# A change to a kernel

A Trainium2 kernel in Tile. Each change is traced through the code before it is run; then its result is given, and at the end why.

## The inputs

From the reference program:

~~~python
D_MODEL = 1024
BATCH = 1
SEQ = 4096
DEPTH = 1
MIX_WIDTH = D_MODEL
CONV_WIDTH = MIX_WIDTH // 2
ATTN_HEADS = 8
HEAD_DIM = (MIX_WIDTH - CONV_WIDTH) // ATTN_HEADS
ATTN_WIDTH = ATTN_HEADS * HEAD_DIM
CONV_K = 3
DILATED_CONFIGS = ((128, 1), (512, 4), (2048, 16))
Q_BLOCK = 128
NUM_BUCKETS = 32
MAX_DISTANCE = 1024
EPS = 1e-6
NEG = -1e30
kernel_name = "hybrid_shortconv_dilated_attn_block"
_drawn_inputs = setup_inputs
def setup_inputs(seed: int = 0) -> dict:
    key = jax.random.key(seed)
    ks = jax.random.split(key, 9)
    proj_cols = 4 * CONV_WIDTH + 4 * ATTN_WIDTH
    x = jax.random.normal(ks[0], (BATCH, SEQ, D_MODEL), jnp.float32)
    norm_w = 1.0 + 0.05 * jax.random.normal(ks[1], (D_MODEL,), jnp.float32)
    w_in = jax.random.normal(ks[2], (D_MODEL, proj_cols), jnp.float32) * D_MODEL ** -0.5
    conv_w = jax.random.normal(ks[3], (CONV_K, CONV_WIDTH), jnp.float32) * CONV_K ** -0.5
    conv_b = 0.01 * jax.random.normal(ks[4], (CONV_WIDTH,), jnp.float32)
    q_norm_w = 1.0 + 0.05 * jax.random.normal(ks[5], (HEAD_DIM,), jnp.float32)
    k_norm_w = 1.0 + 0.05 * jax.random.normal(ks[6], (HEAD_DIM,), jnp.float32)
    rel_bias = 0.5 * jax.random.normal(ks[7], (NUM_BUCKETS, ATTN_HEADS), jnp.float32)
    w_out = jax.random.normal(ks[8], (MIX_WIDTH, D_MODEL), jnp.float32) * MIX_WIDTH ** -0.5
    return {"x": x, "norm_w": norm_w, "w_in": w_in, "conv_w": conv_w, "conv_b": conv_b,
            "q_norm_w": q_norm_w, "k_norm_w": k_norm_w, "rel_bias": rel_bias, "w_out": w_out}
def setup_inputs(seed=0):
    import zlib
    import numpy as np
    out = dict(_drawn_inputs(seed))
    spreads = {}
    factors = {'conv_b': 8.0, 'q_norm_w': 8.0, 'k_norm_w': 8.0, 'rel_bias': 3.227}
    for name, (base, spread) in spreads.items():
        noise = np.random.default_rng([zlib.crc32(name.encode()), seed]).standard_normal(out[name].shape)
        drawn = base * np.exp(spread * noise) if base else spread * noise
        out[name] = __import__('jax').numpy.asarray(drawn.astype(out[name].dtype))
    for name, factor in factors.items():
        out[name] = (out[name] * factor).astype(out[name].dtype)
    return out
~~~

## The kernel

This version passes the check below. Parts that the changes do not touch are left out, as marked.

~~~python
import math
from contextlib import ExitStack
import concourse.bass as bass
import concourse.tile as tile
from concourse import mybir
from concourse._compat import with_exitstack
import concourse._compat as _compat
def _warn_once_fixed(msg, *args, **kwargs):
    kwargs.pop("level", None)
_compat.warn_once_per_call_stack = _warn_once_fixed
_compat.log.warn_once_per_call_stack = _warn_once_fixed
F32 = mybir.dt.float32
F32R = mybir.dt.float32r
F16 = mybir.dt.float16
I32 = mybir.dt.int32
AF = mybir.ActivationFunctionType
OP = mybir.AluOpType
AX = mybir.AxisListType
PSUM = bass.MemoryType.PSUM
DRAM = bass.MemoryType.DRAM
S = 4096
D = 1024
WC = 4 * D
H = 8
DH = 64
KT = D // 128
NT = S // 128
DILS = (1, 4, 16)
HALF = 64
NBK = 32
EPS = 1e-6
RW = 2 * (DH + 2)
P_SCALE = 16384.0
V_SCALE = 1024.0
QK_SCALE = 1024.0
BIG = 3.0e38
VEC = 383
def dap(t, off, dims):
    return bass.AP(tensor=t.tensor, offset=t.offset + off, ap=[list(d) for d in dims])
@with_exitstack
def tile_hybrid_block(
    ctx: ExitStack,
    tc: tile.TileContext,
    x: bass.AP,
    norm_w: bass.AP,
    w_in: bass.AP,
    conv_w: bass.AP,
    conv_b: bass.AP,
    q_norm_w: bass.AP,
    k_norm_w: bass.AP,
    rel_bias: bass.AP,
    w_out: bass.AP,
    onehot: bass.AP,
    out: bass.AP,
):
    nc = tc.nc
    ctx.enter_context(tc.manual_schedule())
    xf = x.rearrange("b s d -> (b s) d")
    of = out.rearrange("b s d -> (b s) d")
    dram = ctx.enter_context(tc.tile_pool(name="dram", bufs=1, space=DRAM))
    hT_d = [dram.tile([128, KT, 256], F32, name=f"hT{c}") for c in range(16)]
    qs_d = dram.tile([H, 128, S], F16, name="qs_d")
    ks_d = dram.tile([H, 128, S], F16, name="ks_d")
    v_d = dram.tile([S, H, 128], F16, name="v_d")
# ... lines 65 to 74 stand in the diff
    cvec = consts.tile([128, DH], F32, name="cvec")
    cw = consts.tile([128, 4, 4], F32, name="cw")
    wh = [wpool.tile([128, 512], F32R, name=f"wh{i}") for i in range(16)]
    wl = [wpool.tile([128, 512], F32R, name=f"wl{i}") for i in range(16)]
    hbh = [wpool.tile([128, KT, 256], F32R, name=f"hbh{i}") for i in range(2)]
    hbl = [wpool.tile([128, KT, 256], F32R, name=f"hbl{i}") for i in range(2)]
    def split(hi, lo, src, hi_eng, lo_eng):
        if hi_eng is nc.scalar:
            nc.scalar.activation(hi, src, AF.Copy)
        else:
# ... lines 85 to 91 stand in the diff
        got = {}
        def dma(n):
            got[n] = stage_in(pieces[n][2])
# ... lines 95 to 114 stand in the diff
        for i in range(8 * g, 8 * g + 8):
            kt, j = i // 2, i % 2
            src = w_out[kt * 128:(kt + 1) * 128, j * 512:(j + 1) * 512]
# ... lines 118 to 123 stand in the diff
    wl2 = [pa.tile([128, 512], F32R, name=f"wl2_{i}") for i in range(16)]
    vinv = pa.tile([128, 512], F32, name="vinv")
    mhalf = pa.tile([128, H], F32, name="mhalf")
    nc.vector.memset(mhalf, -0.5)
    XT = {}
    def load_x(t):
        XT[t] = pa.tile([128, D], F32, name="xt", bufs=2)
        nc.sync.dma_start(XT[t], xf[t * 128:(t + 1) * 128, :])
    load_x(0)
    nwc = pa.tile([128, KT], F32, name="nwc")
    nc.sync.dma_start(nwc, dap(norm_w, 0, [[1, 128], [128, KT]]))
# ... lines 135 to 141 stand in the diff
    ones = pa.tile([128, 128], F32R, name="ones")
    nc.vector.tensor_scalar(ones, jp, 0.0, 1.0, op0=OP.mult, op1=OP.add)
    def w_in_piece(cg, kt):
# ... lines 145 to 170 stand in the diff
        for g in range(2):
            p = ps.tile([128, 4, 128], F32, name=f"pxt{g}")
# ... lines 173 to 179 stand in the diff
            nc.gpsimd.tensor_tensor(lo[:, s], h32, hi[:, s].bitcast(F32), op=OP.subtract)
            nc.sync.dma_start(hT_d[t // 2][:, s, half], h32)
        HT[t] = (hi, lo)
    def mm(ts, j, hi_w, lo_w):
        out = [ps.tile([128, 512], F32, name=f"pd{(j + n) % 4}") for n in range(len(ts))]
        for kt in range(KT):
            for p, t in zip(out, ts):
                hi, lo = HT[t]
                nc.tensor.matmul(p, hi[:, kt, :], hi_w[kt], start=kt == 0, stop=False)
                nc.tensor.matmul(p, hi[:, kt, :], lo_w[kt], start=False, stop=False)
# ... lines 190 to 207 stand in the diff
    def stacks(t, which):
        p = ps.tile([128, H, 128], F16, name="pst", bufs=2)
        q16 = Q16.pop((t, which))
        for h in range(H):
            nc.tensor.transpose(p[:, h, :], q16[:, h, :], ident16)
        e = pa.tile([128, H, 128], F16, name="ste", bufs=2)
        nc.scalar.activation(e, p, AF.Copy)
        dst = qs_d if which == "q" else ks_d
        nc.sync.dma_start(dap(dst, t * 128, [[S, 128], [128 * S, H], [1, 128]]), e)
    def post_v(t, p):
        v16 = pa.tile([128, H, 128], F16, name="h16v")
        pv = p.rearrange("p (h d) -> p h d", h=H)
        nc.scalar.activation(v16[:, :, 0:DH], pv, AF.Copy)
        nc.vector.tensor_tensor(v16[:, :, DH:128], pv, v16[:, :, 0:DH], op=OP.subtract)
        nc.sync.dma_start(v_d[t * 128:(t + 1) * 128], v16)
    def post_z(t, p):
        th = pa.tile([128, 512], F32, name="wk", bufs=3)
        nc.scalar.activation(th, p, AF.Tanh, scale=0.5)
        sz = pa.tile([128, 512], F32, name="sz")
# ... lines 227 to 336 stand in the diff
        nc.sync.dma_start(cw[:, :, j], dap(conv_w, j * 512, [[1, 128], [128, 4]]))
    nc.sync.dma_start(cw[:, :, 3], dap(conv_b, 0, [[1, 128], [128, 4]]))
    nc.vector.tensor_scalar(cw, cw, 0.5, None, op0=OP.mult)
    HP = {}
    def load_h(n, g):
        if n < 32:
            h32 = pb.tile([128, 2, 256], F32, name="hb32", bufs=2)
            nc.sync.dma_start(h32, hT_d[n % 16][:, 2 * g:2 * g + 2])
            HP[n, g] = h32
    def split_h(n, g):
        if n < 32:
            s = slice(2 * g, 2 * g + 2)
            split(hbh[n % 2][:, s], hbl[n % 2][:, s], HP.pop((n, g)), nc.vector, nc.gpsimd)
    MB, GB = {}, {}
    bg = []
    todo = []
    def conv_tail(c, cg, m, gt):
        w = 257 if c == 15 else 256
        cc = pb.tile([128, 257], F32, name="cc")
        cy = pb.tile([128, 257], F32, name="cy", bufs=2)
        k = cw[:, cg, :]
        a = 1 if c == 0 else 0
        t0 = c * 256 - 1
        def f0():
            nc.vector.tensor_scalar(cc[:, :w], m[:, 0:w], k[:, 0:1], k[:, 3:4], op0=OP.mult, op1=OP.add)
        def f1():
            nc.vector.scalar_tensor_tensor(cc[:, :w], m[:, 1:1 + w], k[:, 1:2], cc[:, :w], op0=OP.mult, op1=OP.add)
        def f2():
            nc.vector.scalar_tensor_tensor(cc[:, :w], m[:, 2:2 + w], k[:, 2:3], cc[:, :w], op0=OP.mult, op1=OP.add)
            nc.gpsimd.tensor_tensor(cy[:, :w], cc[:, :w], gt[:, :w], op=OP.mult)
# ... lines 367 to 375 stand in the diff
            for g in range(2):
                cg = 2 * sweep + g
                m = pb.tile([128, 259], F32, name=f"mb{g}", bufs=2)
                gt = pb.tile([128, 257], F32, name=f"gb{g}", bufs=2)
                if c == 0:
                    nc.vector.memset(m[:, 0:2], 0.0)
                    nc.vector.memset(gt[:, 0:1], 0.0)
                else:
                    nc.vector.tensor_copy(m[:, 0:2], MB[g][:, 256:258])
                    nc.vector.tensor_copy(gt[:, 0:1], GB[g][:, 256:257])
                if c == 15:
                    nc.vector.memset(m[:, 258:259], 0.0)
                MB[g], GB[g] = m, gt
                cu = cs = None
                for e, j in enumerate((0, 2, 3, 1)):
                    p = ps.tile([128, 256], F32, name="pc", bufs=3)
                    for kt in range(KT):
                        wj = slice(j * 128, j * 128 + 128)
                        w_h, w_l = wh[g * 8 + kt][:, wj], wl[g * 8 + kt][:, wj]
                        nc.tensor.matmul(p, w_h, hi[:, kt, :], start=kt == 0, stop=False)
                        nc.tensor.matmul(p, w_h, lo[:, kt, :], start=False, stop=False)
                        nc.tensor.matmul(p, w_l, hi[:, kt, :], start=False, stop=kt == KT - 1)
                        if kt < KT - 1:
                            yield
                    if j == 0:
                        cu = pb.tile([128, 256], F32, name="cu")
                        nc.scalar.activation(cu, p, AF.Copy)
                    elif j == 2:
                        nc.vector.tensor_tensor(m[:, 2:258], p, cu, op=OP.mult)
                    elif j == 3:
                        ct = pb.tile([128, 256], F32, name="ct")
                        nc.scalar.activation(ct, p, AF.Tanh, scale=0.5)
                        cs = pb.tile([128, 256], F32, name="cs")
                        nc.vector.scalar_tensor_tensor(cs, ct, 1.0, p, op0=OP.add, op1=OP.mult)
                    else:
                        nc.vector.tensor_tensor(gt[:, 1:257], p, cs, op=OP.mult)
                        todo.extend(conv_tail(c, cg, m, gt))
                    if g == 0:
                        split_h(n + 1, e)
                        load_h(n + 1 + (e + 2) // 4, (e + 2) % 4)
                    yield
                if c == 15:
                    bg.extend(conv_w_tasks(1, g) if sweep == 0 else w_out_tasks(g))
    dense = conv_gen()
    state = dict(done=False, owed=0.0)
    def fill(n):
        state["owed"] += n
        while state["owed"] >= 1.0 and not state["done"]:
            state["owed"] -= 1.0
            if bg:
                bg.pop(0)()
            if todo:
                todo.pop(0)()
            try:
                next(dense)
            except StopIteration:
                state["done"] = True
    qs = [pb.tile([128, S], F16, name=f"qs{i}") for i in range(2)]
    ks = [pb.tile([128, S], F16, name=f"ks{i}") for i in range(2)]
    kx = [pb.tile([128, S], F16, name=f"kx{i}") for i in range(2)]
    bt = pb.tile([128, 3, 2, 256], F32, name="bt")
    def load_bias(pr, g):
        for i in range(2):
            nc.sync.dma_start(bt[:, g, i, :], dap(bv_d, ((2 * pr + i) * 3 + g) * 128 * VEC + 127, [[VEC - 1, 128], [1, 256]]))
    def load_stacks(pr, a, b):
        c = slice(a, b)
        for i in range(2):
            h = 2 * pr + i
            nc.sync.dma_start(qs[i][:, c], qs_d[h, :, c])
            nc.sync.dma_start(ks[i][:, c], ks_d[h, :, c])
            nc.sync.dma_start(kx[i][0:64, c], ks_d[h, 64:128, c])
            nc.sync.dma_start(kx[i][64:128, c], ks_d[h, 0:64, c])
    VR = H * 128
    def v_rows(pr, tok, dims):
        return dap(v_d, tok * VR + pr * 256, dims)
    def load_v(pr, g, grp):
        d = DILS[g]
        vt = pb.tile([128, 12, 256], F16, name="vt", bufs=2)
        if d == 16:
            r = grp * 4
            nc.sync.dma_start(vt[0:64, 0:4, :], v_rows(pr, r, [[16 * VR, 64], [VR, 4], [1, 256]]))
            nc.sync.dma_start(vt[:, 4:8, :], v_rows(pr, 16 * 64 + r, [[16 * VR, 128], [VR, 4], [1, 256]]))
            nc.sync.dma_start(vt[0:64, 8:12, :], v_rows(pr, 16 * 192 + r, [[16 * VR, 64], [VR, 4], [1, 256]]))
        elif d == 4:
            r = grp
            nc.sync.dma_start(vt[0:64, 0, :], v_rows(pr, r, [[4 * VR, 64], [1, 256]]))
            nc.sync.dma_start(vt[:, 1:8, :], v_rows(pr, 4 * 64 + r, [[4 * VR, 128], [512 * VR, 7], [1, 256]]))
            nc.sync.dma_start(vt[0:64, 8, :], v_rows(pr, 4 * 960 + r, [[4 * VR, 64], [1, 256]]))
        else:
            lo = 1 if grp == 0 else 0
            hi = 8 if grp == 3 else 9
            nc.sync.dma_start(vt[:, lo:hi, :], v_rows(pr, 128 * (8 * grp + lo) - 64, [[VR, 128], [128 * VR, hi - lo], [1, 256]]))
            if grp == 0:
                nc.sync.dma_start(vt[0:64, 0, :], v_rows(pr, 0, [[VR, 64], [1, 256]]))
            if grp == 3:
                nc.sync.dma_start(vt[0:64, 8, :], v_rows(pr, S - 64, [[VR, 64], [1, 256]]))
        return vt
    groups = [(pr, g, grp) for pr in range(4) for g in (0, 2, 1) for grp in range(4)]
    units = []
    for gi, (pr, g, grp) in enumerate(groups):
        d = DILS[g]
        for b in range(8):
            if d == 16:
                r, n, nb = grp * 4 + b // 2, b % 2, 2
                vidx = (b // 2 + 4 * n, b // 2 + 4 * n + 4)
            elif d == 4:
                r, n, nb, vidx = grp, b, 8, (b, b + 1)
            else:
                r, n, nb, vidx = 0, 8 * grp + b, 32, (b, b + 1)
            first, last = n == 0, n == nb - 1
            units.append(dict(pr=pr, g=g, d=d, grp=grp, gi=gi, b=b, r=r, q0=128 * n,
                              k0=128 * n - (0 if first else 64), kn=256 - 64 * first - 64 * last,
                              b0=64 if first else 0, vidx=vidx,
                              parts=[(0, 64 if first else 128), (64 if first else 128, 64 if last else 128)]))
    VT, OT, ST = {}, {}, {}
    def cols(d, r, a, n):
        return slice(r + d * a, r + d * (a + n - 1) + 1, d)
    def qk(u):
        U = units[u]
        if U["b"] == 0:
            OT[U["gi"]] = pb.tile([128, 8, 2, DH + 2], F32, name="ot", bufs=2)
        ot = OT[U["gi"]]
        p = ps.tile([128, 2, 256], F32, name="pS", bufs=2)
        L = pb.tile([128, 2, 256], F32, name="L", bufs=3)
        kn, b = U["kn"], U["b"]
        qc, kc = cols(U["d"], U["r"], U["q0"], 128), cols(U["d"], U["r"], U["k0"], kn)
        for i in range(2):
            nc.tensor.matmul(p[:, i, 0:kn], qs[i][:, qc], ks[i][:, kc], start=True, stop=False)
            nc.tensor.matmul(p[:, i, 0:kn], qs[i][:, qc], kx[i][:, kc], start=False, stop=True)
        for i in range(2):
            nc.vector.tensor_tensor_reduce(
                out=L[:, i, 0:kn], in0=p[:, i, 0:kn], in1=bt[:, U["g"], i, U["b0"]:U["b0"] + kn],
                scale=alpha, scalar=BIG, op0=OP.add, op1=OP.min, accum_out=ot[:, b, i, DH:DH + 1])
        for i in range(2):
            nc.scalar.activation(L[:, i, 0:kn], L[:, i, 0:kn], AF.Exp, scale=-1.0,
                                 bias=ot[:, b, i, DH:DH + 1], accum_out=ot[:, b, i, DH + 1:DH + 2])
        ST[u] = L
    def tr(u):
        U = units[u]
        L = ST[u]
        p = ps.tile([128, 2, 2, 128], F32, name="pT", bufs=2)
        hi = pb.tile([128, 2, 2, 128], F16, name="ph", bufs=2)
        lo = pb.tile([128, 2, 2, 128], F16, name="pl", bufs=2)
        for j, (c0, rows) in enumerate(U["parts"]):
            for i in range(2):
                nc.tensor.transpose(p[0:rows, j, i, :], L[:, i, c0:c0 + rows], identf)
        rr = [r for _, r in U["parts"]]
        pieces = [(128, slice(0, 2))] if rr == [128, 128] else [(rr[0], slice(0, 1)), (rr[1], slice(1, 2))]
        for rows, j in pieces:
            nc.scalar.activation(hi[0:rows, j], p[0:rows, j], AF.Copy, scale=P_SCALE)
        for rows, j in pieces:
            nc.vector.scalar_tensor_tensor(lo[0:rows, j], p[0:rows, j], P_SCALE, hi[0:rows, j],
                                           op0=OP.mult, op1=OP.subtract)
        ST[u] = (hi, lo)
    def av(u):
        U = units[u]
        hi, lo = ST.pop(u)
        vt = VT[U["gi"]]
        p = ps.tile([128, 2, DH], F32, name="pO")
        for i in range(2):
            seq = []
            for j, (_, rows) in enumerate(U["parts"]):
                v = vt[0:rows, U["vidx"][j], i * 128:i * 128 + 128]
                seq += [(hi[0:rows, j, i, :], v[:, 0:DH]), (hi[0:rows, j, i, :], v[:, DH:128]),
                        (lo[0:rows, j, i, :], v[:, 0:DH])]
            for n, (a, v) in enumerate(seq):
                nc.tensor.matmul(p[:, i, :], a, v, start=n == 0, stop=n == len(seq) - 1)
        ot = OT[U["gi"]]
        nc.scalar.activation(ot[:, U["b"], :, 0:DH], p, AF.Copy)
        if U["b"] == 7:
            g, grp, d = U["g"], U["grp"], U["d"]
            base, R = U["pr"] * RW, 4 * RW
            src = ot.rearrange("p b i e -> p b (i e)")
            if d == 16:
                for n in range(2):
                    dst = dap(o_d[g], (2048 * n + 4 * grp) * R + base, [[16 * R, 128], [R, 4], [1, RW]])
                    nc.sync.dma_start(dst, src[:, n:8:2, :])
            elif d == 4:
                nc.sync.dma_start(dap(o_d[g], grp * R + base, [[4 * R, 128], [512 * R, 8], [1, RW]]), src)
            else:
                nc.sync.dma_start(dap(o_d[g], 1024 * grp * R + base, [[R, 128], [128 * R, 8], [1, RW]]), src)
# ... lines 557 to 566 stand in the diff
    fill(start)
    qk(0)
    qk(1)
    for u in range(NU):
        U = units[u]
        if U["b"] == 0 and U["gi"] + 1 < len(groups):
            VT[U["gi"] + 1] = load_v(*groups[U["gi"] + 1])
        if u + 2 < NU:
            qk(u + 2)
        fill(per / 3)
        tr(u)
        fill(per / 3)
        if u > 0:
            av(u - 1)
        fill(per / 3)
        if state["done"]:
            for _ in range(4):
# ... lines 584 to 589 stand in the diff
                load_stacks(pr + 1, a, a + 1024)
                if U["b"] == 5:
                    load_stacks(pr + 1, 3072, S)
                    load_bias(pr + 1, 1)
            if U["grp"] == 0 and U["b"] == 0:
                load_bias(pr + 1, 0)
                load_bias(pr + 1, 2)
    av(NU - 1)
    while not state["done"]:
        fill(1)
    run_tasks(todo)
    run_tasks(bg)
    phB.close()
    pc = ctx.enter_context(tc.tile_pool(name="pc", bufs=1))
    ps = ctx.enter_context(tc.tile_pool(name="psC", bufs=1, space=PSUM))
    CL, Y, PR = {}, {}, {}
    def c_load(t):
        ot = pc.tile([128, 3, H, DH + 2], F32, name="co", bufs=4)
        r = slice(t * 128, (t + 1) * 128)
        yc = pc.tile([128, 4, 128], F32, name="cyc", bufs=4)
        nc.sync.dma_start(yc, dap(y_d, t * 128, [[S, 128], [128 * S, 4], [1, 128]]))
        for g in range(3):
            nc.sync.dma_start(ot[:, g].rearrange("p h e -> p (h e)"), o_d[g][r].rearrange("p a e -> p (a e)"))
        sz = pc.tile([128, 512], F32, name="csz", bufs=4)
        nc.sync.dma_start(sz, sz_d[r])
        xr = pc.tile([128, D], F32, name="cxr", bufs=4)
        nc.sync.dma_start(xr, xf[r])
        CL[t] = (ot, sz, yc, xr)
    def conv_part(t):
        yc = CL[t][2]
        hi = pc.tile([128, KT, 128], F32R, name="yh", bufs=3)
        lo = pc.tile([128, KT, 128], F32R, name="yl", bufs=3)
        split(hi[:, 0:4], lo[:, 0:4], yc, nc.scalar, nc.gpsimd)
        Y[t] = [hi, lo, None]
    def join(t):
        ot, sz, _, _ = CL[t]
        nm, dn = ot[:, :, :, DH], ot[:, :, :, DH + 1]
        mn = pc.tile([128, H], F32, name="jm", bufs=2)
        nc.vector.tensor_tensor(mn, nm[:, 0], nm[:, 1], op=OP.min)
        nc.vector.tensor_tensor(mn, mn, nm[:, 2], op=OP.min)
        w = pc.tile([128, 3, H], F32, name="jw", bufs=2)
        nc.vector.tensor_tensor(w, mn[:, None, :].to_broadcast([128, 3, H]), nm, op=OP.subtract)
        nc.scalar.activation(w, w, AF.Exp)
        dd = pc.tile([128, 3, H], F32, name="jd", bufs=2)
        nc.vector.tensor_tensor(dd, w, dn, op=OP.mult)
        den = pc.tile([128, H], F32, name="js", bufs=2)
        nc.vector.tensor_tensor(den, dd[:, 0], dd[:, 1], op=OP.add)
        nc.vector.tensor_tensor(den, den, dd[:, 2], op=OP.add)
        nc.vector.reciprocal(mn, den)
        nc.vector.tensor_tensor(w, w, mn[:, None, :].to_broadcast([128, 3, H]), op=OP.mult)
        a = []
        for g in range(3):
            ag = pc.tile([128, H, DH], F32, name=f"ja{g}", bufs=2)
            eng = nc.gpsimd if g == 2 else nc.vector
            eng.tensor_tensor(ag, ot[:, g, :, 0:DH], w[:, g, :, None].to_broadcast([128, H, DH]), op=OP.mult)
            a.append(ag)
        nc.vector.tensor_tensor(a[0], a[0], a[1], op=OP.add)
        nc.vector.tensor_tensor(a[0], a[0], a[2], op=OP.add)
        nc.vector.tensor_tensor(a[0], a[0], sz.rearrange("p (h e) -> p h e", h=H), op=OP.mult)
        Y[t][2] = a[0].rearrange("p h e -> p (h e)")
    def y_transpose(t):
        hi, lo, ya = Y[t]
        p = ps.tile([128, 4, 128], F32, name="py", bufs=2)
        for j in range(4):
            nc.tensor.transpose(p[:, j, :], ya[:, j * 128:(j + 1) * 128], identf)
        split(hi[:, 4:8], lo[:, 4:8], p, nc.scalar, nc.vector)
    def project(t, half):
        hi, lo, _ = Y[t]
        for j in range(2):
            if half == 0:
                PR[t, j] = ps.tile([128, 512], F32, name="pr", bufs=6)
            p = PR[t, j]
            for kt in range(4 * half, 4 * half + 4):
                w_h, w_l = wh[2 * kt + j], wl[2 * kt + j]
                nc.tensor.matmul(p, hi[:, kt, :], w_h, start=kt == 0, stop=False)
                nc.tensor.matmul(p, hi[:, kt, :], w_l, start=False, stop=False)
                nc.tensor.matmul(p, lo[:, kt, :], w_h, start=False, stop=kt == KT - 1)
        if half == 1:
            xr = CL.pop(t)[3]
            res = pc.tile([128, D], F32, name="res", bufs=2)
            for j in range(2):
                c = slice(j * 512, (j + 1) * 512)
                nc.vector.tensor_tensor(res[:, c], PR.pop((t, j)), xr[:, c], op=OP.add)
            nc.sync.dma_start(of[t * 128:(t + 1) * 128, :], res)
            Y.pop(t)
# ... lines 675 to 683 left out
    for t in range(NT):
        if t + 3 < NT:
            c_load(t + 3)
        if t + 2 < NT:
            conv_part(t + 2)
        if t >= 1 and t + 1 < NT:
            project(t + 1, 0)
        project(t, 1)
        if t + 1 < NT:
            y_transpose(t + 1)
        if t + 2 < NT:
            join(t + 2)
def _onehot():
    import numpy as np
    a = np.zeros((NBK + 1, 3, VEC), np.float32)
    hb, me = NBK // 2, NBK // 4
    for g, d in enumerate(DILS):
        for u in range(VEC):
            j = u - 191
            if abs(j) > HALF:
                a[NBK, g, u] = 1e30
# ... lines 705 to 709 left out
_INS = ['x', 'norm_w', 'w_in', 'conv_w', 'conv_b', 'q_norm_w', 'k_norm_w', 'rel_bias', 'w_out']
_OUTS = [((1, 4096, 1024), 'float32')]
def kernel(**inputs):
# ... lines 713 to 719 left out
    named = [(n, _np.ascontiguousarray(inputs[n])) for n in _INS] + [("onehot", _onehot())]
    for name, a in named:
        arrays[f"in_{name}_dram"] = a
        args.append(nc.dram_tensor(f"in_{name}_dram", a.shape, _mybir.dt.from_np(a.dtype), kind="ExternalInput").ap())
    for i, (shape, dtype) in enumerate(_OUTS):
        dt = _mybir.dt.from_np(_np.dtype(dtype))
        args.append(nc.dram_tensor(f"out_{i}_dram", shape, dt, kind="ExternalOutput").ap())
# ... lines 727 to 729 left out
    got = tuple(r.results[0][f"out_{i}_dram"] for i in range(len(_OUTS)))
    return got[0]
~~~

## The check

Each version is built for the chip and then run in the instruction-level simulator with its race detector on. The run must end, and the outputs must be finite and agree with the reference within bounds. A version can fail by a data race, a semaphore race, a deadlock, NaN or inf, wrong values, a read of memory that it has not written, or a refusal by the build. The simulator fills memory that was never written with NaN and refuses most reads of bytes that still belong to an earlier tile. Tile gives a tile its slot at its first write; tiles of one tag take their slots in the order in which the code first writes them, while other ready work may be reordered; a deadlock over slots is found when the kernel is built.

## Change 1, to the kernel above

~~~diff
--- before.py
+++ after.py
@@ -65,10 +65,11 @@
     sz_d = dram.tile([S, 512], F32, name="sz_d")
     y_d = dram.tile([4, 128, S], F32, name="y_d")
     o_d = [dram.tile([S, 4, RW], F32, name=f"o_d{g}") for g in range(3)]
+    vec_d = dram.tile([H, 3, VEC], F32, name="vec_d")
     bv_d = dram.tile([H, 3, 128, VEC], F32, name="bv_d")
     consts = ctx.enter_context(tc.tile_pool(name="consts", bufs=1))
     wpool = ctx.enter_context(tc.tile_pool(name="wpool", bufs=1))
-    stage = ctx.enter_context(tc.tile_pool(name="stage", bufs=3))
+    stage = [None]
     identf = consts.tile([128, 128], F32, name="identf")
     ident16 = consts.tile([128, 128], F16, name="ident16")
     alpha = consts.tile([128, 1], F32, name="alpha")
@@ -85,7 +86,7 @@
             hi_eng.tensor_copy(hi, src)
         lo_eng.tensor_tensor(lo, src, hi.bitcast(F32), op=OP.subtract)
     def stage_in(src):
-        st = stage.tile([128, 512], F32, name="wst")
+        st = stage[0].tile([128, 512], F32, name="wst")
         nc.sync.dma_start(st if len(src.ap) == 2 else st.rearrange("p (a b) -> p a b", a=src.ap[1][1]), src)
         return st
     def w_tasks(pieces):
@@ -95,20 +96,20 @@
         def spl(n):
             hi, lo, _, he, le = pieces[n]
             split(hi, lo, got.pop(n), he, le)
-        tasks = [lambda: dma(0), lambda: dma(1)]
+        tasks = [lambda n=n: dma(n) for n in range(3)]
         for n in range(len(pieces)):
             tasks.append(lambda n=n: spl(n))
-            if n + 2 < len(pieces):
-                tasks.append(lambda n=n: dma(n + 2))
+            if n + 3 < len(pieces):
+                tasks.append(lambda n=n: dma(n + 3))
         return tasks
-    def run_tasks(tasks):
-        for f in tasks:
-            f()
+    def run_tasks(tasks, n=None):
+        for _ in range(len(tasks) if n is None else min(n, len(tasks))):
+            tasks.pop(0)()
     def conv_w_tasks(sweep, g):
         pieces = []
         for kt in range(KT):
             src = dap(w_in, kt * 128 * WC + (2 * sweep + g) * 128, [[WC, 128], [512, 4], [1, 128]])
-            pieces.append((wh[g * 8 + kt], wl[g * 8 + kt], src, nc.scalar, nc.gpsimd))
+            pieces.append((wh[g * 8 + kt], wl[g * 8 + kt], src, nc.scalar, nc.gpsimd if kt % 2 else nc.vector))
         return w_tasks(pieces)
     def w_out_tasks(g):
         pieces = []
@@ -118,6 +119,7 @@
             pieces.append((wh[i], wl[i], src, nc.scalar, nc.gpsimd if i % 2 else nc.vector))
         return w_tasks(pieces)
     phA = ExitStack()
+    stage[0] = phA.enter_context(tc.tile_pool(name="stageA", bufs=4))
     pa = phA.enter_context(tc.tile_pool(name="pa", bufs=1))
     ps = phA.enter_context(tc.tile_pool(name="psA", bufs=1, space=PSUM))
     wh2 = [pa.tile([128, 512], F32R, name=f"wh2_{i}") for i in range(16)]
@@ -135,7 +137,7 @@
     cq = pa.tile([128, 3, DH], F32, name="cq")
     nc.sync.dma_start(cq[:, 0, :], dap(q_norm_w, 0, [[0, 128], [1, DH]]))
     nc.sync.dma_start(cq[:, 1, :], dap(k_norm_w, 0, [[0, 128], [1, DH]]))
-    jp = pa.tile([128, 128], I32, name="jp")
+    jp = pa.tile([128, 128], I32, name="wk", bufs=3)
     nc.gpsimd.iota(jp, pattern=[[1, 128]], base=0, channel_multiplier=-1)
     nc.vector.tensor_scalar(identf, jp, 0.0, None, op0=OP.is_equal)
     nc.vector.tensor_copy(ident16, identf)
@@ -145,26 +147,29 @@
         return w_in[kt * 128:(kt + 1) * 128, cg * 512:(cg + 1) * 512]
     def w_in_tasks(cg, hi, lo):
         return w_tasks([(hi[kt], lo[kt], w_in_piece(cg, kt), nc.scalar, nc.vector) for kt in range(KT)])
-    def rsqrt(ss, n, scale, mul, tag):
-        ms = pa.tile([128, n], F32, name="rs_m" + tag, bufs=2)
-        r0 = pa.tile([128, n], F32, name="rs_r" + tag, bufs=2)
-        tt = pa.tile([128, n], F32, name="rs_t" + tag, bufs=2)
+    def rsqrt1(ss, n, scale, tag):
+        ms = pa.tile([128, n], F32, name="rs_m" + tag, bufs=4)
+        r0 = pa.tile([128, n], F32, name="rs_r" + tag, bufs=4)
         nc.vector.tensor_scalar(ms, ss, scale, EPS, op0=OP.mult, op1=OP.add)
         nc.gpsimd.tensor_tensor(r0, ms, mhalf[:, :n], op=OP.pow)
+        return ms, r0
+    def rsqrt2(rs, mul):
+        ms, r0 = rs
+        tt = pa.tile(ms.shape, F32, name=f"rs_t{ms.shape[1]}", bufs=2)
         nc.vector.tensor_tensor(tt, r0, r0, op=OP.mult)
         nc.vector.tensor_tensor(tt, tt, ms, op=OP.mult)
         nc.vector.tensor_scalar(tt, tt, -0.5 * mul, 1.5 * mul, op0=OP.mult, op1=OP.add)
         nc.vector.tensor_tensor(r0, r0, tt, op=OP.mult)
         return r0
-    XN, HT = {}, {}
-    def stats(t):
-        xn = XT[t]
+    HT = {}
+    RX = {}
+    def stats1(t):
         sq = pa.tile([128, D], F16, name="xsq")
         ss = pa.tile([128, 1], F32, name="ssx", bufs=2)
-        nc.scalar.activation(sq, xn, AF.Square, accum_out=ss)
-        r = rsqrt(ss, 1, 1.0 / D, 1.0, "x")
-        nc.vector.tensor_scalar(xn, xn, r, None, op0=OP.mult)
-        XN[t] = xn
+        nc.scalar.activation(sq, XT[t], AF.Square, accum_out=ss)
+        RX[t] = rsqrt1(ss, 1, 1.0 / D, "x")
+    def stats2(t):
+        nc.vector.tensor_scalar(XT[t], XT[t], rsqrt2(RX.pop(t), 1.0), None, op0=OP.mult)
     def x_transpose(t):
         half = slice((t % 2) * 128, (t % 2) * 128 + 128)
         hi, lo = hbh[(t // 2) % 2][:, :, half], hbl[(t // 2) % 2][:, :, half]
@@ -173,7 +178,7 @@
             h32 = pa.tile([128, 4, 128], F32, name="h32", bufs=3)
             for k in range(4):
                 kt = 4 * g + k
-                nc.tensor.transpose(p[:, k, :], XN[t][:, kt * 128:(kt + 1) * 128], identf)
+                nc.tensor.transpose(p[:, k, :], XT[t][:, kt * 128:(kt + 1) * 128], identf)
             s = slice(4 * g, 4 * g + 4)
             nc.vector.tensor_tensor(h32, p, nwc[:, s, None].to_broadcast([128, 4, 128]), op=OP.mult)
             nc.scalar.activation(hi[:, s], h32, AF.Copy)
@@ -190,18 +195,22 @@
                 nc.tensor.matmul(p, lo[:, kt, :], hi_w[kt], start=False, stop=kt == KT - 1)
         return out
     Q16 = {}
-    def post_qk(t, which, p):
+    PQ = {}
+    def post_qk1(t, which, p):
         sq = pa.tile([128, 512], F32, name="wk", bufs=3)
         nc.scalar.activation(sq, p, AF.Square)
         ss = pa.tile([128, H], F32, name="ssq", bufs=2)
         nc.vector.tensor_reduce(ss, sq.rearrange("p (h d) -> p h d", h=H), axis=AX.X, op=OP.add)
-        r = rsqrt(ss, H, 1.0 / DH, 1.0 if which == "q" else QK_SCALE, "q")
+        PQ[t, which] = (p, rsqrt1(ss, H, 1.0 / DH, "q"))
+    def post_qk2(t, which):
+        p, rs = PQ.pop((t, which))
+        r = rsqrt2(rs, 1.0 if which == "q" else QK_SCALE)
         qn = pa.tile([128, H, DH], F32, name="wk", bufs=3)
         nc.vector.tensor_tensor(qn, p.rearrange("p (h d) -> p h d", h=H),
                                 r[:, :, None].to_broadcast([128, H, DH]), op=OP.mult)
         if which == "q":
             nc.vector.tensor_tensor(qn, qn, cvec[:, None, :].to_broadcast([128, H, DH]), op=OP.mult)
-        q16 = pa.tile([128, H, 128], F16, name="h16" + which, bufs=2 if which == "q" else 1)
+        q16 = pa.tile([128, H, 128], F16, name="h16" + which)
         nc.scalar.activation(q16[:, :, 0:DH], qn, AF.Copy)
         nc.vector.tensor_tensor(q16[:, :, DH:128], qn, q16[:, :, 0:DH], op=OP.subtract)
         Q16[t, which] = q16
@@ -227,110 +236,204 @@
         nc.vector.scalar_tensor_tensor(sz, th, 1.0, p, op0=OP.add, op1=OP.mult)
         nc.gpsimd.tensor_tensor(sz, sz, vinv, op=OP.mult)
         nc.sync.dma_start(sz_d[t * 128:(t + 1) * 128], sz)
-    def v_scale():
-        pcs = ps.tile([128, 512], F32, name="pxt0")
-        for kt in range(KT):
-            st = stage_in(w_in_piece(6, kt))
-            nc.scalar.activation(wh2[kt], st, AF.Abs, scale=nwc[:, kt:kt + 1])
-            nc.tensor.matmul(pcs, ones, wh2[kt], start=kt == 0, stop=kt == KT - 1)
-        vs = pa.tile([128, 512], F32, name="sz")
-        nc.vector.tensor_scalar(vinv, pcs, 1e-30, None, op0=OP.max)
-        nc.vector.reciprocal(vs, vinv)
-        nc.vector.tensor_scalar(vs, vs, V_SCALE, None, op0=OP.mult)
-        nc.vector.tensor_scalar(vinv, vinv, 0.5 / (V_SCALE * P_SCALE), None, op0=OP.mult)
-        return vs
-    def load_wv(vs):
-        for kt in range(KT):
-            st = stage_in(w_in_piece(6, kt))
-            nc.vector.tensor_tensor(st, st, vs, op=OP.mult)
-            split(wh2[kt], wl2[kt], st, nc.scalar, nc.vector)
-    def bias_rows():
-        rb = pa.tile([NBK + 1, H], F32, name="rb")
-        nc.vector.memset(rb, 1.0)
-        nc.sync.dma_start(rb[0:NBK, :], rel_bias)
-        ria = pa.tile([128, 1], F32, name="ria")
-        nc.vector.reciprocal(ria, alpha)
-        for g in range(3):
-            oh = pa.tile([128, 512], F32, name="wk", bufs=3)
-            bv = pa.tile([128, 512], F32, name="sz")
-            nc.sync.dma_start(oh[0:NBK + 1, 0:VEC], onehot[:, g, :])
-            p = ps.tile([128, 512], F32, name="pxt0")
-            nc.tensor.matmul(p[0:H, 0:VEC], rb, oh[0:NBK + 1, 0:VEC], start=True, stop=True)
-            nc.vector.tensor_scalar(bv[0:H, 0:VEC], p[0:H, 0:VEC], ria[0:H, :], BIG, op0=OP.mult, op1=OP.min)
-            nc.sync.dma_start(dap(bv_d, g * 128 * VEC, [[3 * 128 * VEC, H], [VEC, 128], [1, VEC]]),
-                              bv[0:H, None, 0:VEC].to_broadcast([H, 128, VEC]))
+    VS = {}
+    def v_scale_tasks():
+        pcs = ps.tile([128, 512], F32, name="pst", bufs=2)
+        got = {}
+        def dma(n):
+            got[n] = stage_in(w_in_piece(6, n))
+        def add(n):
+            nc.scalar.activation(wh2[n], got.pop(n), AF.Abs, scale=nwc[:, n:n + 1])
+        def fin():
+            for n in range(KT):
+                nc.tensor.matmul(pcs, ones, wh2[n], start=n == 0, stop=n == KT - 1)
+            vs = pa.tile([128, 512], F32, name="sz")
+            nc.vector.tensor_scalar(vinv, pcs, 1e-30, None, op0=OP.max)
+            nc.vector.reciprocal(vs, vinv)
+            nc.vector.tensor_scalar(vs, vs, V_SCALE, None, op0=OP.mult)
+            nc.vector.tensor_scalar(vinv, vinv, 0.5 / (V_SCALE * P_SCALE), None, op0=OP.mult)
+            VS[0] = vs
+        tasks = [lambda n=n: dma(n) for n in range(3)]
+        for n in range(KT):
+            tasks.append(lambda n=n: add(n))
+            if n + 3 < KT:
+                tasks.append(lambda n=n: dma(n + 3))
+        return tasks + [fin]
+    def w_v_tasks():
+        got = {}
+        def dma(n):
+            got[n] = stage_in(w_in_piece(6, n))
+        def spl(n):
+            st = got.pop(n)
+            nc.vector.tensor_tensor(st, st, VS[0], op=OP.mult)
+            split(wh2[n], wl2[n], st, nc.scalar, nc.vector)
+        tasks = [lambda n=n: dma(n) for n in range(3)]
+        for n in range(KT):
+            tasks.append(lambda n=n: spl(n))
+            if n + 3 < KT:
+                tasks.append(lambda n=n: dma(n + 3))
+        return tasks
+    rb = pa.tile([NBK + 1, H], F32, name="rb")
+    ria = pa.tile([128, 1], F32, name="ria")
+    def bias_rows(g):
+        if g == 0:
+            nc.vector.memset(rb, 1.0)
+            nc.sync.dma_start(rb[0:NBK, :], rel_bias)
+            nc.vector.reciprocal(ria, alpha)
+        oh = pa.tile([128, 512], F32, name="wk", bufs=3)
+        bv = pa.tile([128, 512], F32, name="sz")
+        nc.sync.dma_start(oh[0:NBK + 1, 0:VEC], onehot[:, g, :])
+        p = ps.tile([128, 512], F32, name="pxt0")
+        nc.tensor.matmul(p[0:H, 0:VEC], rb, oh[0:NBK + 1, 0:VEC], start=True, stop=True)
+        nc.vector.tensor_scalar(bv[0:H, 0:VEC], p[0:H, 0:VEC], ria[0:H, :], BIG, op0=OP.mult, op1=OP.min)
+        nc.sync.dma_start(vec_d[:, g, :], bv[0:H, 0:VEC])
+    def bias_copies(g):
+        nc.sync.dma_start(dap(bv_d, g * 128 * VEC, [[3 * 128 * VEC, H], [VEC, 128], [1, VEC]]),
+                          dap(vec_d, g * VEC, [[3 * VEC, H], [0, 128], [1, VEC]]))
     def first_chunk():
         for g in range(4):
             st = stage_in(hT_d[0][:, 2 * g:2 * g + 2])
             s = slice(2 * g, 2 * g + 2)
             split(hbh[0][:, s], hbl[0][:, s], st.rearrange("p (k a) -> p k a", k=2), nc.scalar, nc.vector)
-    stats(0)
+    def gains():
+        nc.vector.scalar_tensor_tensor(cq[:, 2, :], cq[:, 0, :], -0.125, cq[:, 1, :], op0=OP.mult, op1=OP.mult)
+        cab = pa.tile([128, DH], F32, name="cab")
+        nc.vector.scalar_tensor_tensor(cab, cq[:, 2, :], -1.0, cq[:, 2, :], op0=OP.mult, op1=OP.max)
+        cm = pa.tile([128, 2], F32, name="cm")
+        nc.vector.tensor_reduce(cm[:, 0:1], cab, axis=AX.X, op=OP.max)
+        nc.vector.tensor_scalar(cm[:, 0:1], cm[:, 0:1], 1e-30, None, op0=OP.max)
+        nc.vector.tensor_scalar(alpha, cm[:, 0:1], 1.0 / (QK_SCALE * QK_SCALE), None, op0=OP.mult)
+        nc.vector.reciprocal(cm[:, 1:2], cm[:, 0:1])
+        nc.vector.tensor_scalar(cvec, cq[:, 2, :], cm[:, 1:2], QK_SCALE, op0=OP.mult, op1=OP.mult)
+    WQ, WK, WV, WZ = (wh[0:8], wl[0:8]), (wh[8:16], wl[8:16]), (wh2[0:8], wl2[0:8]), (wh2[8:16], wl2[8:16])
     load_x(1)
-    run_tasks(w_in_tasks(4, wh[0:8], wl[0:8]))
+    tq = w_in_tasks(4, *WQ)
+    run_tasks(tq, 3)
+    stats1(0)
+    stats2(0)
     x_transpose(0)
-    stats(1)
+    run_tasks(tq, 2)
+    stats1(1)
+    run_tasks(tq, 2)
+    stats2(1)
     x_transpose(1)
-    nc.vector.scalar_tensor_tensor(cq[:, 2, :], cq[:, 0, :], -0.125, cq[:, 1, :], op0=OP.mult, op1=OP.mult)
-    cab = pa.tile([128, DH], F32, name="cab")
-    nc.vector.scalar_tensor_tensor(cab, cq[:, 2, :], -1.0, cq[:, 2, :], op0=OP.mult, op1=OP.max)
-    cm = pa.tile([128, 2], F32, name="cm")
-    nc.vector.tensor_reduce(cm[:, 0:1], cab, axis=AX.X, op=OP.max)
-    nc.vector.tensor_scalar(cm[:, 0:1], cm[:, 0:1], 1e-30, None, op0=OP.max)
-    nc.vector.tensor_scalar(alpha, cm[:, 0:1], 1.0 / (QK_SCALE * QK_SCALE), None, op0=OP.mult)
-    nc.vector.reciprocal(cm[:, 1:2], cm[:, 0:1])
-    nc.vector.tensor_scalar(cvec, cq[:, 2, :], cm[:, 1:2], QK_SCALE, op0=OP.mult, op1=OP.mult)
-    run_tasks(w_in_tasks(5, wh[8:16], wl[8:16]))
-    pq = mm((0, 1), 0, wh[0:8], wl[0:8])
-    vs = v_scale()
-    pk = mm((0, 1), 2, wh[8:16], wl[8:16])
-    run_tasks(w_in_tasks(7, wh2[8:16], wl2[8:16]))
+    run_tasks(tq)
     load_x(2)
-    for t in range(2):
-        post_qk(t, "q", pq[t])
-        post_qk(t, "k", pk[t])
-    load_wv(vs)
-    pz = mm((0, 1), 0, wh2[8:16], wl2[8:16])
+    load_x(3)
+    pq = mm((0, 1), 0, *WQ)
+    gains()
+    run_tasks(w_in_tasks(5, *WK))
+    pk = mm((0, 1), 2, *WK)
+    tz = w_in_tasks(7, *WZ)
+    run_tasks(tz, 3)
+    post_qk1(0, "q", pq[0])
+    post_qk1(1, "q", pq[1])
+    run_tasks(tz, 4)
+    post_qk2(0, "q")
+    run_tasks(tz, 2)
     stacks(0, "q")
+    post_qk2(1, "q")
+    run_tasks(tz)
+    pz = mm((0, 1), 0, *WZ)
+    tv = v_scale_tasks()
+    run_tasks(tv, 3)
+    post_qk1(0, "k", pk[0])
+    post_qk1(1, "k", pk[1])
+    stats1(2)
+    stats1(3)
+    post_qk2(0, "k")
+    stacks(1, "q")
+    stats2(2)
+    x_transpose(2)
+    run_tasks(tv, 4)
     stacks(0, "k")
-    load_x(3)
-    stats(2)
-    x_transpose(2)
+    post_qk2(1, "k")
+    stats2(3)
+    x_transpose(3)
+    run_tasks(tv, 4)
+    stacks(1, "k")
+    pq = mm((2, 3), 2, *WQ)
+    run_tasks(tv)
     for t in range(2):
         post_z(t, pz[t])
-    pv = mm((0, 1), 2, wh2[0:8], wl2[0:8])
-    stacks(1, "q")
-    stacks(1, "k")
-    stats(3)
+    tv = w_v_tasks()
+    run_tasks(tv, 3)
+    post_qk1(2, "q", pq[0])
+    post_qk1(3, "q", pq[1])
+    pk = mm((2, 3), 0, *WK)
+    run_tasks(tv, 4)
+    post_qk2(2, "q")
+    run_tasks(tv, 4)
+    pz = mm((2, 3), 2, *WZ)
+    stacks(2, "q")
+    post_qk2(3, "q")
+    run_tasks(tv, 4)
+    post_qk1(2, "k", pk[0])
+    post_qk1(3, "k", pk[1])
+    post_qk2(2, "k")
+    run_tasks(tv)
+    load_x(4)
+    load_x(5)
+    pv = mm((0, 1), 0, *WV)
+    stacks(3, "q")
+    stacks(2, "k")
+    post_qk2(3, "k")
+    for t in range(2):
+        post_z(t + 2, pz[t])
+    stats1(4)
+    stats2(4)
+    x_transpose(4)
+    pv2 = mm((2, 3), 2, *WV)
+    stacks(3, "k")
     for t in range(2):
         post_v(t, pv[t])
-    pq = mm((2,), 0, wh[0:8], wl[0:8])[0]
-    for t in range(2, NT):
-        post_qk(t, "q", pq)
+    stats1(5)
+    stats2(5)
+    pq = mm((4,), 0, *WQ)[0]
+    for t in range(2):
+        post_v(t + 2, pv2[t])
+    tw = []
+    for t in range(4, NT):
+        if t == NT - 1:
+            tw = conv_w_tasks(0, 0)
+            run_tasks(tw, 3)
+        post_qk1(t, "q", pq)
         if t + 1 < NT:
             x_transpose(t + 1)
         if t + 2 < NT:
             load_x(t + 2)
-        pk = mm((t,), 1, wh[8:16], wl[8:16])[0]
-        post_qk(t, "k", pk)
-        pv = mm((t,), 2, wh2[0:8], wl2[0:8])[0]
+        post_qk2(t, "q")
+        run_tasks(tw, 6)
+        pk = mm((t,), 1, *WK)[0]
+        post_qk1(t, "k", pk)
+        run_tasks(tw, 6)
+        pv = mm((t,), 2, *WV)[0]
         stacks(t, "q")
+        post_qk2(t, "k")
+        if t == NT - 1:
+            run_tasks(tw)
+            tw = conv_w_tasks(0, 1)
+            run_tasks(tw, 9)
         post_v(t, pv)
         if t + 2 < NT:
-            stats(t + 2)
-        if t == NT - 1:
-            run_tasks(conv_w_tasks(0, 0))
-        pz = mm((t,), 3, wh2[8:16], wl2[8:16])[0]
+            stats1(t + 2)
+        pz = mm((t,), 3, *WZ)[0]
+        run_tasks(tw)
         post_z(t, pz)
+        if t + 2 < NT:
+            stats2(t + 2)
         if t + 1 < NT:
-            pq = mm((t + 1,), 0, wh[0:8], wl[0:8])[0]
+            pq = mm((t + 1,), 0, *WQ)[0]
         stacks(t, "k")
-        if t == 4:
-            bias_rows()
+        if 6 <= t < 9:
+            bias_rows(t - 6)
+        if 9 <= t < 12:
+            bias_copies(t - 9)
         if t == NT - 2:
             first_chunk()
-    run_tasks(conv_w_tasks(0, 1))
     phA.close()
     phB = ExitStack()
+    stage[0] = phB.enter_context(tc.tile_pool(name="stageB", bufs=3))
     pb = phB.enter_context(tc.tile_pool(name="pb", bufs=1))
     ps = phB.enter_context(tc.tile_pool(name="psB", bufs=1, space=PSUM))
     for j in range(3):
@@ -367,9 +470,9 @@
         def f3():
             nc.sync.dma_start(y_d[cg, :, t0 + a:t0 + w], cy[:, a:w])
         return [f0, f1, f2, f3]
+    load_h(1, 0)
+    load_h(1, 1)
     def conv_gen():
-        load_h(1, 0)
-        load_h(1, 1)
         for n in range(32):
             sweep, c = divmod(n, 16)
             hi, lo = hbh[n % 2], hbl[n % 2]
@@ -557,10 +660,6 @@
     load_stacks(0, 0, 1024)
     load_bias(0, 0)
     VT[0] = load_v(*groups[0])
-    for a in range(1024, S, 1024):
-        load_stacks(0, a, a + 1024)
-    load_bias(0, 2)
-    load_bias(0, 1)
     NU = len(units)
     start, tail = 32, 14
     per = (2048 - start) / (NU - tail)
@@ -584,6 +683,12 @@
                 if bg:
                     bg.pop(0)()
         pr = U["pr"]
+        if pr == 0 and U["g"] == 0 and U["grp"] == 0:
+            if 1 <= U["b"] < 4:
+                load_stacks(0, 1024 * U["b"], 1024 * U["b"] + 1024)
+            if U["b"] == 4:
+                load_bias(0, 2)
+                load_bias(0, 1)
         if pr < 3 and U["g"] == 1:
             if U["grp"] == 3 and U["b"] in (1, 3, 5):
                 a = {1: 0, 3: 1024, 5: 2048}[U["b"]]
~~~

### Trace

1. The hunks in order:
- `vec_d` is added in DRAM, and `stage` becomes a holder filled per phase: 4 slots in A, 3 in B.
- `w_tasks` loads three pieces ahead, `run_tasks` pops, and odd/even engines alternate in `conv_w_tasks`.
- `jp` moves into tag `wk` (3 slots).
- `rsqrt`, `stats` and `post_qk` are each split in two, with `rs_m`/`rs_r` at 4 slots and `h16q` at 1.
- `v_scale` and `load_wv` become task lists. `pcs` moves to tag `pst` (2), and `vs` stays in tag `sz`.
- `bias_rows` writes `vec_d`, and `bias_copies` broadcasts it to `bv_d`.
- The phase A prologue is rewritten for tiles 0 to 5. The loop starts at t = 4, with the conv weights interleaved at t = 31.
- `load_h(1, 0/1)` moves out of the generator. The remaining `load_stacks` and `load_bias` calls move into the unit loop.

2. Stage slots. `tasks = [... dma(n) for n in range(3)]`, then spl(0), dma(3), spl(1), dma(4). At most three pieces are live in four slots (A) or three slots (B). `tz` is drained before `tv` starts, and the first `tv` before the second. At t = 31 the first `tw` has 3 + 8 + 5 = 16 tasks: 3 + 6 + 6 are run and `run_tasks(tw)` takes the last. `first_chunk` at t = 30 consumes each tile at once. The second `tw` ends before `phA.close()`. No fault here.

3. Weights overwritten at t = 31. `conv_w_tasks(0, 0)` writes wh[0:8], whose last reader, `mm((31,), 0, *WQ)`, was issued at t = 30. `conv_w_tasks(0, 1)` writes wh[8:16] after `mm((31,), 1, *WK)`. Both writes follow their readers.

4. Half buffers. Tiles 0, 1 use hbh[0] and 2, 3 use hbh[1]. `x_transpose(4)` overwrites hbh[0], first half. The last read of HT[0] is `pv = mm((0, 1), 0, *WV)`, issued before it. `x_transpose(5)` in the loop touches the second half, also after `pv`. `pv2` reads hbh[1], and `x_transpose(6)` comes at t = 5, after it. At t = 30 `first_chunk` writes hbh[0] while tiles 30, 31 live in hbh[1]. XT has two slots: `load_x(2)` follows both early transposes, and `load_x(4)` follows transposes 2 and 3.

5. PSUM. pxt0, pxt1, pd0 to pd3 and two pst make eight banks. `pcs` is 2 KiB, one bank, as is a pst tile of 8 x 128 fp16. Accumulator order: pq pd0/1, pk pd2/3, and pz pd0/1 after both `post_qk2(…, "q")`. Next pq(2,3) takes pd2/3 after both k posts, then pk(2,3) takes pd0/1 after both `post_z`. Then `pz = mm((2, 3), 2, *WZ)` takes pd3 while `post_qk2(3, "q")`, written later, still reads pq[1] there. Is that a cycle? The matmul on TensorE waits for the VectorE multiply that reads `p` into `qn`. That multiply needs a `wk` slot, freed by the `tensor_reduce` of tile 2's `sq`, and `rsqrt2`. Neither needs a later TensorE instruction. `stacks(2, "q")` stands behind pz on TensorE, but only the later write of `q16` needs it, after `p` has been read. This wait resolves across engines.

6. The single-slot h16 tags: post_qk2(1,q) follows stacks(0,q), (2,q) follows stacks(1,q), (3,q) follows stacks(2,q), and (4,q) follows stacks(3,q). The k side alternates likewise. Closed by the printed order.

7. Tag `sz`. `pa` has bufs=1, and all three uses, `vs`, post_z's `sz` and `bv`, give no bufs, so there is one 2 KiB slot. `fin` runs in the last `run_tasks(tv)` of the first list: `vs = pa.tile(..., name="sz")`, `nc.vector.reciprocal(vs, vinv)`, `VS[0] = vs`. The next lines are
`for t in range(2): post_z(t, pz[t])`
and only then `tv = w_v_tasks()`. Its spl(n) reads the tile: `nc.vector.tensor_tensor(st, st, VS[0], op=OP.mult)`, for n = 0 to 7, with n = 7 in the last `run_tasks(tv)`.

8. What does post_z(0) wait for? `nc.vector.scalar_tensor_tensor(sz, th, 1.0, p, ...)` is the first write of a new `sz` tile. The only slot belongs to `vs`, which is released after all its accessors, the eight later multiplies included. Those multiplies are VectorE instructions too, standing behind this write. The Trainium skill's architecture page gives each engine its own instruction stream, and its tensor engine page calls the VectorE queue strict FIFO. In code order, then, post_z(0) waits on spl(7) and spl(7) waits behind post_z(0). That is a cycle inside one engine.

9. Can reordering open it? The multiplies read only staged pieces and `vs`, so a scheduler free to move work on every engine could place all eight, with their splits and stage DMAs, before post_z's write. But the kernel enters `tc.manual_schedule()`, and its hand-woven `fill`/`run_tasks` interleaving only makes sense if issue order is kept. The old code had `load_wv(vs)` ahead of every `post_z`. A case already present, the third `vt` load issued before `av(u - 1)` reads the old slot, crosses from the sync queue to TensorE, so it does not show that one engine's stream may be reordered. The cycle stands in kept order.

10. Bias. `vec_d[:, g, :]` is written at t = 6..8 and read by `bias_copies` at t = 9..11. The source offset g*VEC with stride 3*VEC matches [H, 3, VEC], so every byte read was written. `rb` and `ria` are filled at g = 0, after `gains()` wrote alpha.

11. Moved loads. Unit 7 reads keys up to column 832 + 256 = 1088; qk(7) is issued at u = 5, and columns 1024 to 2047 are loaded at u = 1. Unit 15 reads up to 2112, with qk at u = 13 and the load at u = 2. Bias g = 2 is first read by qk(32) at u = 30 and is loaded at u = 4. In order.

12. Weighing. The strongest finding is the one `sz` slot: post_z(0) claims it while VectorE has yet to issue the readers of `vs`. In code order this cannot finish, and the build should report a slot deadlock. The remaining doubt is whether the scheduler may lift the multiplies ahead. The forecast is a deadlock.

Verdict before the run: it deadlocks (chance of passing: 14 in 100).

### Result

The version deadlocked.

~~~text
DeadlockException: Deadlock detected!
Tile wk_820 (needed by I-821, InstActivation from kernel.py::201) is waiting for a slot of tag 'wk' (without tag= or offset=, a tile's tag is its name) of pool 'pa' (bufs=3); all of that tag's slots are held by wk_794, wk_800, wk_812.
Tile pd0_828 (needed by I-830, InstMatmult from kernel.py::193) is waiting for a slot of tag 'pd0' (without tag= or offset=, a tile's tag is its name) of pool 'psA' (bufs=1); all of that tag's slots are held by pd0_518.
Tile sz_796 (needed by I-797, InstTensorScalarPtr from kernel.py::236) is waiting for a slot of tag 'sz' (without tag= or offset=, a tile's tag is its name) of pool 'pa' (bufs=1); all of that tag's slots are held by sz_789.
If the tiles on a line above must be live at the same time, raise bufs= for their tag or give some of them another tag.
  line 832, in kernel: with _tile.TileContext(nc) as tc:
~~~

## Trying a fix

Steps 7 to 9 found it: sz_796 is post_z(0)'s `sz`, sz_789 is `vs`, and the one `sz` slot closes the VectorE cycle. wk_820 on ScalarE and pd0_828 on TensorE queue behind it. `vs` needs another slot; `h16v` is idle until post_v(0).

~~~diff
--- before.py
+++ after.py
@@ -248,5 +248,5 @@
             for n in range(KT):
                 nc.tensor.matmul(pcs, ones, wh2[n], start=n == 0, stop=n == KT - 1)
-            vs = pa.tile([128, 512], F32, name="sz")
+            vs = pa.tile([128, 512], F32, name="h16v")
             nc.vector.tensor_scalar(vinv, pcs, 1e-30, None, op0=OP.max)
             nc.vector.reciprocal(vs, vinv)
~~~

`vs` takes 2048 bytes, exactly a `h16v` tile of 8 x 128 fp16, so phase A grows by nothing. The first post_v follows the last multiply by `VS[0]`, and `post_z` finds `sz` free. The risk is a hidden fault: `pz` for tiles 2, 3 and `pv` for tiles 0, 1 claim pd3 and pd1 before `post_qk2` reads them, yet those waits cross from TensorE to VectorE and need nothing behind them. Chance of passing: 87 in 100.

The patched version passed the check.

The pass confirms that moving `vs` out of tag `sz` opens the cycle, and that the waits on pd3 and pd1 resolve across engines. It settles nothing about the chip. The patch cures the fault by separating the two lifetimes, and keeps the change's order. The forecast's "`post_z` finds `sz` free" holds for post_z(0). The `sz` write of post_z(1) still waits for the DMA out of post_z(0)'s tile.

## Why change 1 failed

The deciding rule, one slot held until the old tile's last accessor, comes from the message and the code. The deadlock shows that the build did not place the readers ahead of the blocked write. That `tc.manual_schedule()` keeps the code's order there is inferred. The in-order VectorE queue of the Trainium skill's tensor engine page governs instructions once they are placed, and does not by itself stop a scheduler from placing the readers first. The earlier kernel used the same tag for `vs`, but `load_wv(vs)` ran before every `post_z`, so the multiplies stood ahead of the write that needed their slot.

On a chip. The build stops while the instructions are being ordered, so no program exists and nothing reaches a chip.

The trace in hindsight. Steps 7 and 8 decided it, and both hold. Step 9 left open whether the multiplies could be lifted ahead of `post_z`; the reported deadlock shows they were not. Its reliance on `tc.manual_schedule()` was partly inference. Step 5 closed its suspicion about `mm((2, 3), 2, *WZ)` waiting on `post_qk2(3, "q")` by reasoning, and the patched version, which keeps those lines and passes, agrees.

To carry over. When a preparatory computation is split into tasks and interleaved with other work, list every tile it keeps for later tasks, and check that, while it is held, its tag still has a slot for every other tile of that tag first written before the last of those tasks, above all where that write and those reads share an engine.
